# A change to a kernel

A Trainium2 kernel in raw Bass. Each change is traced through the code before it is run; then its result is given, and at the end why.

## The inputs

From the reference program:

~~~python
D_MODEL = 1024
BATCH = 1
SEQ = 256
DEPTH = 2
CTX_LEN = 256
GRID_W = 64
FOURIER_WIDTH = D_MODEL // 4
FOURIER_GROUPS = 4
FOURIER_GROUP_DIM = FOURIER_WIDTH // FOURIER_GROUPS
POOL_WINDOWS = (2, 4, 8, 16)
POOL_WIDTH = D_MODEL // 4
POOL_GROUP_DIM = POOL_WIDTH // len(POOL_WINDOWS)
HEAD_DIM = 64
Q_WIDTH = D_MODEL // 2
N_HEADS = Q_WIDTH // HEAD_DIM
N_KV_HEADS = N_HEADS // 4
GQA_GROUP = N_HEADS // N_KV_HEADS
KV_WIDTH = N_KV_HEADS * HEAD_DIM
ROPE_THETA = 10000.0
ROPE_AX_FREQS = HEAD_DIM // 4
Q_BLOCK = 128
N_BRANCHES = 3
OFF_P = FOURIER_WIDTH
OFF_Q = OFF_P + POOL_WIDTH
OFF_K = OFF_Q + Q_WIDTH
OFF_V = OFF_K + KV_WIDTH
OFF_G = OFF_V + KV_WIDTH
IN_COLS = OFF_G + N_BRANCHES * D_MODEL
PEER_HEADS = 8
PEER_KEYS = 128
PEER_EXPERTS = PEER_KEYS * PEER_KEYS
PEER_TOPK = 16
PEER_KEY_DIM = 128
PEER_QDIM = 2 * PEER_KEY_DIM
PEER_CHUNK = 128
EPS = 1e-6
MIX_WIDTH = 2 * D_MODEL
BLOCK = 128
SWA_HEADS = (MIX_WIDTH // 4) // HEAD_DIM
SWA_WINDOW = 128
def setup_inputs(seed=0):
    out = dict(first_inputs(seed))
    for name, value in second_inputs(seed + 1).items():
        if name != "x":
            out[name + "_2"] = value
    return out
def setup_inputs(seed=0):
    import zlib
    import numpy as np
    out = dict(_drawn_inputs(seed))
    spreads = {}
    factors = {'ctx': 2.732,
     'norm_mix': 4.743,
     'pool_scale': 6.209,
     'q_norm': 8.0,
     'k_norm': 8.0,
     'norm_ffn': 3.415,
     'swa_sinks_2': 8.0,
     'ssm_norm_w_2': 3.658,
     'norm_xq_w_2': 8.0,
     'norm_mem_w_2': 8.0}
    for name, (base, spread) in spreads.items():
        noise = np.random.default_rng([zlib.crc32(name.encode()), seed]).standard_normal(out[name].shape)
        drawn = base * np.exp(spread * noise) if base else spread * noise
        out[name] = jnp.asarray(drawn.astype(out[name].dtype))
    for name, factor in factors.items():
        out[name] = (out[name] * factor).astype(out[name].dtype)
    return out
~~~

## The kernel

This version passes the check below. Parts that the changes do not touch are left out, as marked.

~~~python
from contextlib import ExitStack
from itertools import islice
import numpy as np
import concourse.bass as bass
from concourse import mybir
from concourse.alu_op_type import AluOpType as ALU
ACT = mybir.ActivationFunctionType
F32 = mybir.dt.float32
U32 = mybir.dt.uint32
I32 = mybir.dt.int32
AX = mybir.AxisListType.X
P = 128
# ... lines 13 to 15 left out
DEPTH = 2
# ... lines 17 to 38 left out
class Signal:
    def __init__(self, nc, name):
        self.sem = nc.alloc_semaphore(name)
        self.total = 0
        self.base = 0
        self.watch = None
    def one(self, by=1):
        self.total += by
        return self.sem, by
    def at(self, n):
        if self.watch:
            self.watch(n)
        return self.sem, self.base + n
    def now(self):
        return self.sem, self.total
# ... lines 54 to 89 left out
def build_kernel(nc, io, out):
# ... lines 91 to 101 left out
    gate_rows = area("gate_rows", 4 * DM)
# ... lines 103 to 122 left out
    step_v, step_a = signal("step_v"), signal("step_a")
# ... lines 124 to 130 left out
    spread_f, spread_d = signal("spread_f"), signal("spread_d")
# ... lines 132 to 142 left out
    def open_stage():
        for s in every:
            s.base = s.total
    def chain(eng, step, ins):
        ins.then_inc(*step.one())
        eng.wait_ge(*step.now())
# ... lines 149 to 248 left out
    for n_load, (_, _, load_parts) in enumerate(plan):
# ... lines 250 to 258 left out
        landing.append(landed[slot].now())
    memory_kv = nc.dram_tensor("memory_kv", (DEPTH, P, 2, 2048), F32).ap()
    fallen_dram = nc.dram_tensor("fallen_rows", (DEPTH, 8, 256), F32).ap()
    acs_dram = nc.dram_tensor("acs_rows", (DEPTH, 16, 256), F32).ap()
# ... lines 263 to 271 left out
    def issue_loads(sp, small=iter(()), each=4):
# ... lines 273 to 299 left out
    def release(signal_=None):
        used.append((signal_ or products).now())
# ... lines 302 to 368 left out
    def run_guest(work, tensor, vector, scalar, sync):
        block = work.block
        start = meeting.total
# ... lines 372 to 404 left out
    def setup_stage():
# ... lines 406 to 434 left out
        def vector(dve):
            dve.memset(columns, 0.0).then_inc(*step_v.one())
            dve.wait_ge(*step_v.now())
# ... lines 438 to 444 left out
        with nc.Block() as block:
# ... lines 446 to 450 left out
            def _(pe):
                pe.wait_ge(*packs_loaded.now())
# ... lines 453 to 478 left out
    def small_loads(sp):
# ... lines 480 to 485 left out
        for l in range(DEPTH):
            for j, name in enumerate(("q_norm", "k_norm")):
                yield sp.dma_start(head_gain[:, (2 * l + j) * HD:(2 * l + j + 1) * HD],
                                   io[name][l:l + 1, :].broadcast_to([P, HD])).then_inc(*small_loaded.one(16))
        r = 0
        for name in ("swa_sinks_2", "b_forget_2", "dt_bias_2", "a_log_2", "d_skip_2"):
            w = io[name].shape[1]
            for l in range(DEPTH):
                yield sp.dma_start(small_rows[:, r:r + w], io[name][l:l + 1, :].broadcast_to([P, w])).then_inc(*small_loaded.one(16))
                r += w
    def load_beside(sp):
        load_inputs(sp)
        small_queue.append(small_loads(sp))
        sp.wait_ge(*loaded.now())
# ... lines 500 to 506 left out
    def await_small(sp):
        rest_of_small(sp)
        issue_loads(sp)
        sp.wait_ge(*small_loaded.now())
# ... lines 511 to 518 left out
    def ada_bias(l, j0, j1, ns):
        c0 = where["ada_b"][0] + 48 * l
        return columns[:, c0 + j0:c0 + j1].unsqueeze(2).broadcast_to([P, j1 - j0, ns])
    def make_gain(dve, l, which, ns):
        m, name = ((1, "norm_mix"), (4, "norm_ffn"))[which]
        g = columns[:, where[name][0] + 8 * l:where[name][0] + 8 * l + 8]
        chain(dve, step_v, dve.scalar_tensor_tensor(
            out=gains[which][:, :, 0:ns], in0=mods_v[:, 8 * m:8 * m + 8, 0:ns], scalar=1.0,
            in1=g.unsqueeze(2).broadcast_to([P, 8, ns]), op0=ALU.add, op1=ALU.mult))
# ... lines 528 to 716 left out
        chain(dve, step_v, dve.tensor_tensor(out=mods_v[:, j0:j1, 0:1], in0=raw[:, j0:j1, 0:1],
                                             in1=ada_bias(1, j0, j1, 1), op=ALU.add))
# ... lines 719 to 880 left out
    def linear_stage(jobs, beside=None, sync=None, ahead=None):
# ... lines 882 to 943 left out
        def vector(dve):
# ... lines 945 to 949 left out
            for g, (job, it, e) in enumerate(groups):
# ... lines 951 to 956 left out
                if isinstance(dst, tuple):
# ... lines 958 to 964 left out
                    else:
# ... lines 966 to 968 left out
                        dve.wait_ge(*read_v.now())
# ... lines 970 to 1014 left out
    def branch_stage(l, s):
        open_stage()
        units = range(2)
        turned_f = mixed[:, 2048 * s:2048 * s + 1024].rearrange("p (u n) -> p u n", u=2)
        pooled = mixed[:, 2048 * s + 1024:2048 * s + 1536].rearrange("p (u n) -> p u n", u=2)
        def tensor(pe):
            for u, ch in enumerate(units):
# ... lines 1022 to 1034 left out
            for u, ch in enumerate(units):
                yield 2 * len(units) + 2 * u + 1
# ... lines 1037 to 1042 left out
        def vector(dve):
            for u in range(len(units)):
# ... lines 1045 to 1047 left out
            for u, ch in enumerate(units):
                yield 4.0
                dve.wait_ge(*products.at(2 * len(units) + 2 * u + 1))
                dve.tensor_copy(four_t[s][:, ch, :], psum[:, 2 * u, 0:256]).then_inc(*read_v.one())
        def scalar(act):
            for u in range(len(units)):
# ... lines 1054 to 1056 left out
            for u, ch in enumerate(units):
                yield 2 * len(units) + 2 * u + 2
                act.wait_ge(*products.at(2 * len(units) + 2 * u + 2))
# ... lines 1060 to 1067 left out
    def rotate_work(l, tiles, base, cos, sin, axes, gains):
# ... lines 1069 to 1075 left out
        def vector(dve):
            for t in tiles:
# ... lines 1078 to 1080 left out
                h0 = 10 - n
                xh = x.rearrange("p (h d) -> p h d", d=HD)
                yield 5.0
                if gains:
                    a = work[0].rearrange("p (h d) -> p h d", d=HD)[:, h0:10, :]
                    chain(dve, step_v, dve.tensor_tensor(out=a, in0=xh, in1=xh, op=ALU.mult))
                    chain(dve, step_v, dve.tensor_reduce(stats[:, h0:10], a, AX, ALU.add))
                    inverse_root(dve, stats[:, 10 + h0:20], stats[:, h0:10], stats[:, 24:24 + 3 * n], HD)
                    chain(dve, step_v, dve.tensor_tensor(
                        out=xh, in0=xh, in1=stats[:, 10 + h0:20].unsqueeze(2).broadcast_to([P, n, HD]), op=ALU.mult))
                    q_gain, k_gain = (head_gain[:, (2 * l + j) * HD:(2 * l + j + 1) * HD] for j in range(2))
                    if h0 == 0:
                        q = x[:, 0:512]
                        chain(dve, step_v, dve.tensor_tensor(
                            out=q.rearrange("p (h d) -> p h d", d=HD) if t < 2 else paired(dst[:, 0:512]),
                            in0=q.rearrange("p (h d) -> p h d", d=HD) if t < 2 else halves(q),
                            in1=q_gain.unsqueeze(1).broadcast_to([P, 8, HD]) if t < 2 else
                            q_gain.unsqueeze(1).unsqueeze(1).broadcast_to([P, 2, 4, HD]), op=ALU.mult))
                    yield 5.0
                    k_dst = (x if t < 2 else dst)[:, 512:640].rearrange("p (h d) -> p h d", d=HD)
                    chain(dve, step_v, dve.tensor_tensor(out=k_dst, in0=xh[:, n - 2:n, :],
                                                         in1=k_gain.unsqueeze(1).broadcast_to([P, 2, HD]), op=ALU.mult))
                if t < 2:
                    a, b = work[0], work[1]
                    c, s = cos[:, t, :], sin[:, t, :]
                    chain(dve, step_v, dve.tensor_tensor(out=a.rearrange("p (h d) -> p h d", d=HD), in0=xh,
                                                         in1=c.unsqueeze(1).broadcast_to([P, 10, HD]), op=ALU.mult))
# ... lines 1108 to 1110 left out
                    for side in range(2):
                        chain(dve, step_v, dve.tensor_tensor(
                            out=bv[:, :, :, side, :], in0=xv[:, :, :, 1 - side, :],
                            in1=sv[:, :, side, :].unsqueeze(1).broadcast_to([P, 10, axes, f]), op=ALU.mult))
# ... lines 1115 to 1119 left out
    def attention_stage(units, temps, wide, filler=(), sync=None):
        open_stage()
        deep = 2 if host[0] or filler else 3
        n = len(units)
# ... lines 1124 to 1166 left out
        def tensor(pe):
            filling, done = fill(pe), 0
            for i in range(n + 3):
                if i < n:
                    u = units[i]
# ... lines 1172 to 1180 left out
                if 0 <= i - 2 < n:
# ... lines 1182 to 1189 left out
                    for k in range(units[j]["keys"] // P):
                        mm = pe.transpose(psum[:, deep + j % 2, k * P:k * P + P], p_buf[j % 3][:, k * P:k * P + P], ident)
                    mm.then_inc(*products.one())
                if i >= 3:
# ... lines 1194 to 1198 left out
                    kt = units[j]["keys"] // P
                    for mk in units[j]["outputs"]:
# ... lines 1201 to 1206 left out
        def vector(dve):
            for i in range(n + 4):
                if i < n:
                    u = units[i]
# ... lines 1211 to 1214 left out
                    if u.get("aside"):
                        u["aside"](dve)
# ... lines 1217 to 1232 left out
                if 1 <= i <= n:
                    j = i - 1
                    keys = units[j]["keys"]
                    total, extra, inv = (soft[:, 4 * (j % 3) + q:4 * (j % 3) + q + 1] for q in (1, 2, 3))
                    dve.wait_ge(*ready_a.at(j + 1))
                    if units[j].get("sink") is not None:
                        chain(dve, step_v, dve.tensor_tensor(out=total, in0=total, in1=extra, op=ALU.add))
                    if hosted():
                        dve.reciprocal(inv, total).then_inc(*ready_v.one())
                        continue
                    chain(dve, step_v, dve.reciprocal(inv, total))
                    dve.tensor_scalar(p_buf[j % 3][:, 0:keys], p_buf[j % 3][:, 0:keys], inv, None,
                                      ALU.mult).then_inc(*ready_v.one())
                if i >= 4 and not hosted():
                    j = i - 4
                    dve.wait_ge(*products.at(nth_product(j, 2)))
                    for mk in units[j]["outputs"]:
                        ins = dve.tensor_copy(mk["dst"], product(j, mk))
                    ins.then_inc(*read_v.one())
        def scalar(act):
            emptying, done = empty(act), 0
            for i in range(n + 4 if hosted() else n + 2):
# ... lines 1255 to 1257 left out
                if i < n:
                    u = units[i]
# ... lines 1260 to 1264 left out
                    neg, total, extra = (soft[:, 4 * (i % 3) + q:4 * (i % 3) + q + 1] for q in range(3))
# ... lines 1266 to 1268 left out
                    act.activation(p_buf[i % 3][:, 0:keys], src, ACT.Exp, bias=neg, accum_out=total).then_inc(*ready_a.one())
                if hosted() and 1 <= i <= n:
                    j = i - 1
                    probs = p_buf[j % 3][:, 0:units[j]["keys"]]
                    act.wait_ge(*ready_v.at(divided(j)))
                    act.activation(probs, probs, ACT.Copy, scale=soft[:, 4 * (j % 3) + 3:4 * (j % 3) + 4]).then_inc(*scaled.one())
                if 2 <= i < n + 2:
                    j = i - 2
                    keys = units[j]["keys"]
# ... lines 1278 to 1282 left out
                if hosted() and i >= 4:
# ... lines 1284 to 1286 left out
                    for mk in units[j]["outputs"]:
# ... lines 1288 to 1290 left out
    def merge_stage(l, s, part="all", place=None, beside=None):
# ... lines 1292 to 1299 left out
        units, gate_at, branch_at = [], [], []
        count = 0
        for job in jobs:
            gates, branches = job[2:]
            units += [(job, t) for t in tiles]
# ... lines 1305 to 1335 left out
        def scalar(act):
            for q, ((_, _, gates, _), _) in enumerate(units):
# ... lines 1338 to 1344 left out
        def vector(dve):
            others = beside(dve) if beside else iter(())
            for q, ((cb, br, gates, branches), t) in enumerate(units):
# ... lines 1348 to 1371 left out
                dve.wait_ge(*read_v.now())
# ... lines 1373 to 1388 left out
    def keys_stage(l, s):
# ... lines 1390 to 1427 left out
        def vector(dve):
# ... lines 1429 to 1443 left out
            dve.wait_ge(*step_v.now())
# ... lines 1445 to 1470 left out
        if l == 0:
            lifted_free[s] = products.now()
# ... lines 1473 to 1480 left out
    def sixteen(dve, searches):
        last = [None] * len(searches)
        for part in range(5):
            for i, (values, indices, src) in enumerate(searches):
# ... lines 1485 to 1494 left out
                last[i] = step_v.now()
    def search_work(dve, t, by_pairs=False):
        cand = [search_area(t)[:, CANDIDATES * i:CANDIDATES * i + CANDIDATES] for i in range(2)]
        both = search_area(t)[:, 0:2 * CANDIDATES].rearrange("p (i n) -> p i n", i=2)
        for h in range(0, PEER_HEADS, 2):
# ... lines 1500 to 1502 left out
            dve.wait_ge(*step_v.now())
            sides = best[:, 2 * h:2 * h + 4, :].rearrange("p (i s) k -> p i s k", s=2)
            for a0, n, width, c0 in ((0, 4, 16, 0), (4, 12, 4, 64)):
                a = sides[:, :, 0, a0:a0 + n].unsqueeze(3).broadcast_to([P, 2, n, width])
                b = sides[:, :, 1, 0:width].unsqueeze(2).broadcast_to([P, 2, n, width])
                dve.tensor_tensor(out=both[:, :, c0:c0 + n * width].rearrange("p i (a b) -> p i a b", a=n), in0=a, in1=b,
                                  op=ALU.add).then_inc(*step_v.one())
            dve.wait_ge(*step_v.now())
            sixteen(dve, [(top[:, 16 * g:16 * g + 16], pos_u[:, 16 * g:16 * g + 16], cand[g - h]) for g in (h, h + 1)])
            if by_pairs and h < PEER_HEADS - 2:
                dve.wait_ge(*step_v.now())
# ... lines 1514 to 1528 left out
        chain(dve, step_v, dve.tensor_tensor(out=first, in0=first, in1=scratch_u, op=ALU.max))
        chain(dve, step_v, dve.tensor_scalar(rough, first, 4.0, None, ALU.mult))
        chain(dve, step_v, dve.scalar_tensor_tensor(out=rough, in0=first, scalar=12.0, in1=rough, op0=ALU.add, op1=ALU.min))
        chain(dve, step_v, dve.scalar_tensor_tensor(out=second, in0=rough, scalar=-4.0, in1=pos, op0=ALU.mult, op1=ALU.add))
    def pair_indices(dve, t, h):
# ... lines 1534 to 1536 left out
        known = step_v.now()
        last = [None, None]
        def step(i, ins):
            ins.then_inc(*step_v.one())
            last[i] = step_v.now()
        places(dve, pos_u[:, cols], pair_u[0], pair_f[0], pair_f[1])
        last = [step_v.now()] * 2
        for i in range(2):
            dve.wait_ge(*last[i])
            step(i, dve.tensor_tensor(out=hot[i].rearrange("p (j r) -> p j r", r=16),
                                      in0=pair_f[i].unsqueeze(2).broadcast_to([P, 2 * TOPK, 16]),
                                      in1=iota16.unsqueeze(1).broadcast_to([P, 2 * TOPK, 16]), op=ALU.is_equal))
        dve.wait_ge(*known)
        for i in range(2):
# ... lines 1551 to 1553 left out
            step(i, dve.tensor_tensor(out=eq4, in0=eq4, in1=keys.unsqueeze(2).broadcast_to([P, 2, TOPK, 16]), op=ALU.mult))
# ... lines 1555 to 1558 left out
        chain(dve, step_v, dve.scalar_tensor_tensor(out=side_f, in0=gathered_i[0], scalar=128.0, in1=gathered_i[1],
                                                    op0=ALU.mult, op1=ALU.add))
# ... lines 1561 to 1563 left out
    def last_picks(l, t, after):
        open_stage()
        def vector(dve):
            pair_indices(dve, t, PEER_HEADS - 2)
            dve.wait_ge(*step_v.now())
# ... lines 1569 to 1575 left out
    def softmax_work(t):
        def vector(dve):
            tv = top.rearrange("p (h k) -> p h k", k=TOPK)
            chain(dve, step_v, dve.tensor_reduce(spare[:, 0:8], tv, AX, ALU.max))
            dve.tensor_tensor(out=tv, in0=tv, in1=spare[:, 0:8].unsqueeze(2).broadcast_to([P, 8, TOPK]),
# ... lines 1581 to 1586 left out
            chain(dve, step_v, dve.tensor_tensor(out=gv, in0=gv, in1=spare[:, 16:24].unsqueeze(2).broadcast_to([P, 8, TOPK]),
# ... lines 1588 to 1593 left out
    def topk_stage(l, t):
# ... lines 1595 to 1599 left out
        def vector(dve):
            if t % 2:
                if stored.total:
                    dve.wait_ge(*stored.now())
                for i, _ in enumerate(search_work(dve, t)):
                    yield 2.6 if i % 3 == 2 else 2.2
                dve.wait_ge(*step_v.now())
# ... lines 1607 to 1609 left out
            for side in range(2):
                yield 3.6
                eq = hot.rearrange("p (j r) -> p j r", r=16)
                step(dve, dve.tensor_tensor(out=eq, in0=(side_f, second_f)[side].unsqueeze(2).broadcast_to([P, PICKS, 16]),
                                            in1=iota16.unsqueeze(1).broadcast_to([P, PICKS, 16]), op=ALU.is_equal))
                eq4 = hot.rearrange("p (h j r) -> p h j r", h=PEER_HEADS, r=16)
                keys = best_i.rearrange("p (h s) k -> p h s k", s=2)[:, :, side, :]
                step(dve, dve.tensor_tensor(out=eq4, in0=eq4, in1=keys.unsqueeze(2).broadcast_to([P, PEER_HEADS, TOPK, 16]),
# ... lines 1618 to 1635 left out
    class RowWork:
        def __init__(self, block, s, scratch):
            self.block, self.s = block, s
            self.first = rows_used.total
# ... lines 1640 to 1675 left out
        def keep(self, dve, t):
            dve.tensor_copy(kept_row, mixed_v[:, t, :]).then_inc(*kept.one())
            dve.wait_ge(*kept.now())
# ... lines 1679 to 1767 left out
    def experts_stage(s, gelu_row, guests, sync=None, follows=None):
        first, picked0 = rows_used.total, 2 * gather_count[0]
# ... lines 1770 to 1792 left out
        with nc.Block(no_gpsimd_drain=follows is not None) as block:
# ... lines 1794 to 1809 left out
            def _(sp):
                issue_loads(sp)
                if stored.total:
                    sp.wait_ge(*stored.now())
        rows_used.total += PICKS * 4
# ... lines 1815 to 1827 left out
    def first_attention(s):
# ... lines 1829 to 1835 left out
        units = []
        for t in tiles:
            for half in range(2):
                for c in range(4):
                    rows = slice(64 * half, 64 * half + 64)
                    span = slice((t % 2) * P, (t % 2) * P + P)
                    units.append(dict(
# ... lines 1843 to 1846 left out
        attention_stage(units, sims_area[:, 0:7 * wide], wide)
# ... lines 1848 to 1966 left out
    acs_places = [(0, 4, gate_rows[:, 3072:4096]), (4, 4, proj2[:, 0, 1280:2304]), (8, 4, proj2[:, 1, 1280:2304]),
                  (12, 2, proj2[:, 0, 0:512]), (14, 2, proj2[:, 1, 0:512])]
    acs_spread = [dst[:, 256 * i:256 * i + 256] for _, n, dst in acs_places for i in range(n)]
# ... lines 1970 to 1974 left out
    def await_memory():
        open_stage()
        def scalar(act):
            act.wait_ge(*loaded.now())
# ... lines 1979 to 1981 left out
    def memory_products(l):
# ... lines 1983 to 1990 left out
        evicted = read_a.now()
# ... lines 1992 to 1995 left out
    def small_work(l):
# ... lines 1997 to 2002 left out
        def bc(v, n):
            return v.unsqueeze(1).broadcast_to([P, 2, n])
# ... lines 2005 to 2011 left out
            step(dve.tensor_tensor(out=z[:, :, 8:24], in0=dt_raw, in1=bc(dt_bias[l], 16), op=ALU.add))
            step(dve.tensor_scalar(r, z, -1.0, None, ALU.mult))
            dve.tensor_tensor(out=e, in0=z, in1=r, op=ALU.min).then_inc(*ready_v.one())
            dve.wait_ge(*ready_a.at(2))
            step(dve.tensor_scalar(r, e, 2.0, None, ALU.add))
            step(dve.reciprocal(s, r))
            step(dve.tensor_tensor(out=r, in0=e, in1=s, op=ALU.mult))
            step(dve.tensor_tensor(out=s, in0=r, in1=r, op=ALU.mult))
            step(dve.tensor_scalar(acc, s, 1.0 / 19, None, ALU.mult))
            for odd in (17, 15, 13, 11, 9, 7, 5, 3):
                step(dve.scalar_tensor_tensor(out=acc, in0=acc, scalar=1.0 / odd, in1=s, op0=ALU.add, op1=ALU.mult))
            step(dve.scalar_tensor_tensor(out=acc, in0=acc, scalar=1.0, in1=r, op0=ALU.add, op1=ALU.mult))
            step(dve.tensor_scalar(acc, acc, 2.0, None, ALU.mult))
            step(dve.scalar_tensor_tensor(out=softened, in0=z, scalar=0.0, in1=acc, op0=ALU.max, op1=ALU.add))
            step(dve.tensor_scalar(z[:, :, 0:8], softened[:, :, 0:8], -1.0, None, ALU.mult))
            dve.tensor_tensor(out=decays, in0=softened[:, :, 8:24], in1=bc(a_row, 16), op=ALU.mult).then_inc(*ready_v.one())
            step(dve.memset(raw_conv[:, :, 0:3], 0.0))
            for c in range(12):
                dst = conv[:, c, :]
                step(dve.tensor_scalar(dst, raw_conv[:, c, 0:256], columns[:, cw + c:cw + c + 1],
                                       columns[:, cb + c:cb + c + 1], ALU.mult, ALU.add))
                for k in range(1, 4):
                    ins = dve.scalar_tensor_tensor(out=dst, in0=raw_conv[:, c, k:k + 256],
                                                   scalar=columns[:, cw + 12 * k + c:cw + 12 * k + c + 1],
                                                   in1=dst, op0=ALU.mult, op1=ALU.add)
                    if k < 3:
                        step(ins)
                ins.then_inc(*ready_v.one())
                if c >= 2:
                    finish(dve, c - 2)
            finish(dve, 10)
            finish(dve, 11)
            dve.wait_ge(*read_a.at(4))
            for _ in rotate(dve):
                pass
            dve.wait_ge(*products.at(products_before + 1))
            step(dve.tensor_copy(cum_f, psum[:, banks[0], 0:16].rearrange("p (t h) -> p t h", t=2)))
            step(dve.tensor_copy(acs, psum[:, banks[1], 0:32].rearrange("p (t h) -> p t h", t=2)))
            dve.tensor_copy(fallen_rows[0:8, :], psum[0:8, banks[0], 256:512]).then_inc(*step_v.one())
            dve.tensor_copy(acs_rows[0:16, :], psum[0:16, banks[1], 256:512]).then_inc(*step_v.one())
        def finish(dve, c):
            dve.wait_ge(*ready_a.at(2 + c + 1))
            dve.wait_ge(*ready_v.at(2 + c + 1))
            dve.scalar_tensor_tensor(out=conv[:, c, :], in0=tanh[c % 4], scalar=1.0, in1=conv[:, c, :],
                                     op0=ALU.add, op1=ALU.mult).then_inc(*read_v.one())
        def scalar(act):
            act.activation(a_row, a_log[l], ACT.Exp).then_inc(*ready_a.one())
            act.wait_ge(*ready_v.at(1))
            act.activation(e, e, ACT.Exp).then_inc(*ready_a.one())
            yield
            for c in range(12):
                act.wait_ge(*ready_v.at(2 + c + 1))
                if c >= 4:
                    act.wait_ge(*read_v.at(c - 3))
                act.activation(tanh[c % 4], conv[:, c, :], ACT.Tanh).then_inc(*ready_a.one())
                yield
        def tensor(pe, banks):
            pe.wait_ge(*ready_v.at(2))
            for bank, src, n in ((banks[0], z[:, :, 0:8], 8), (banks[1], decays, 16)):
                for t in range(2):
                    for k in range(2):
                        pe.matmul(psum[:, bank, n * t:n * t + n], upper[:, k, t * P:t * P + P], src[:, k, :],
                                  start=k == 0, stop=k == 1)
            for bank, src, n in ((banks[0], softened[:, :, 0:8], 8), (banks[1], decays, 16)):
                for k in range(2):
                    mm = pe.matmul(psum[0:n, bank, 256:512], src[:, k, :], upper[:, k, :], start=k == 0, stop=k == 1)
            mm.then_inc(*products.one())
        return vector, scalar, tensor
    def second_attention(l):
        qa_t = heads[:, 0:1024].rearrange("p (c t) -> p c t", c=4)
        ka_t = heads[:, 1024:1280]
        qb_t = heads[:, 1280:2304].rearrange("p (c t) -> p c t", c=4)
        kb_t = heads[:, 2304:3328].rearrange("p (c t) -> p c t", c=4)
        groups = []
        for t in range(2):
            span = slice(t * P, t * P + P)
            groups.append(([mixed_v[:, t, c * P:c * P + P] for c in range(4)], [(0, 512, qa_t[:, :, span], HD ** -0.5)]))
            groups.append(([mixed_v[:, t, 512:640]], [(0, 128, ka_t[:, span], 1.0)]))
            groups.append(([proj2[:, t, 1280 + c * P:1408 + c * P] for c in range(4)], [(0, 512, qb_t[:, :, span], HD ** -0.5)]))
            groups.append(([proj2[:, t, 1792 + c * P:1920 + c * P] for c in range(4)], [(0, 512, kb_t[:, :, span], 1.0)]))
# ... lines 2092 to 2111 stand in the diff
            for half in range(2):
                for c in range(4):
                    rows = slice(64 * half, 64 * half + 64)
                    h = 4 * half + c
                    units.append(dict(
                        keys=seen, scores=[(qa_t[rows, c, t * P:t * P + P], ka_t[rows, 0:seen])], mask=band[:, t, 0:seen],
                        sink=sinks[l][:, h:h + 1],
                        outputs=[dict(values=lambda k, half=half: proj2[:, k, 640 + 64 * half:704 + 64 * half],
                                      p0=0, np=128, c0=0, w=64, turned=False, dst=y_v[:, t, h * 64:h * 64 + 64])]))
        for t in range(2):
            seen = P * (t + 1)
            for h in range(8):
                rows = slice(64 * (h % 2), 64 * (h % 2) + 64)
                units.append(dict(
                    keys=seen, scores=[(qb_t[rows, h // 2, t * P:t * P + P], kb_t[rows, h // 2, 0:seen])],
                    mask=fox_mask[t][:, h, :], shift=cum_f[:, t, h:h + 1],
# ... lines 2128 to 2141 stand in the diff
        open_stage()
        cb = heads[:, 0:768].rearrange("p (g n) -> p g n", g=2)
        decay = [heads[:, 768 + 384 * i:1152 + 384 * i] for i in range(2)]
        kernel_ = [heads[:, 1536 + 384 * i:1920 + 384 * i] for i in range(2)]
        by_head = x_rows.rearrange("p t (h d) -> p t h d", d=64)
        dt_by_head = x_dt.rearrange("p t (h d) -> p t h d", d=64)
        order = [(0, 0), (0, 1), (1, 0), (1, 1), (0, 2), (1, 2), (0, 3), (1, 3)]
        def summed(h):
            return h + 3
        def first_half(pe):
            for n, (t, i) in enumerate(order[:4]):
                pe.wait_ge(*gated.at(n + 1))
                for q in range(4):
                    mm = pe.transpose(psum[:, 4 + n, q * P:q * P + P], y_v[:, t, (4 * i + q) * P:(4 * i + q + 1) * P], ident)
                mm.then_inc(*filled.one())
                yield
            for b in range(2):
                w = take(pe, ("w_out2", l, b, 0))
                for t in range(2):
                    if b == 0:
                        pe.wait_ge(*emptied.at(2 * t + 2))
                    elif t == 0:
                        pe.wait_ge(*emptied.at(4))
                    for k in range(KD):
                        mm = pe.matmul(psum[:, 4 + 2 * b + t, :], y_t[:, k, t * P:t * P + P], w[:, k, :],
                                       start=k == 0, stop=k == KD - 1)
                        if k == KD - 1:
                            mm.then_inc(*filled.one())
                            if t == 1:
                                release(filled)
                        yield
        def tensor(pe):
            others = first_half(pe)
            for g in range(2):
                pe.matmul(psum[:, g, 0:256], conv[:, 8 + g, 0:128], conv[:, 10 + g, :], start=True, stop=True)
                pe.matmul(psum[:, g, 256:384], conv[:, 8 + g, 128:256], conv[:, 10 + g, 128:256],
                          start=True, stop=True).then_inc(*products.one())
            for h in range(16):
                m = kernel_[h % 2]
                pe.wait_ge(*ready_v.at(h + 1))
                if h % 8 == 0:
                    pe.wait_ge(*read_v.at(2 + h // 4))
                xs = [x_dt[:, t, h * 64:h * 64 + 64] for t in range(2)]
                c0 = 64 * (h % 8)
                pe.matmul(psum[:, 0, c0:c0 + 64], m[:, 0:128], xs[0], start=True, stop=True)
                pe.matmul(psum[:, 1, c0:c0 + 64], m[:, 128:256], xs[0], start=True, stop=False)
                pe.matmul(psum[:, 1, c0:c0 + 64], m[:, 256:384], xs[1], start=False, stop=True).then_inc(*products.one())
                for _ in range(1 if h < 4 else 0 if h < 5 else 3):
                    next(others, None)
            for _ in others:
                pass
        def scale_rows(dve, dst, by, g):
            chain(dve, step_v, dve.tensor_tensor(out=dst[:, :, 8 * g:8 * g + 8, :], in0=by_head[:, :, 8 * g:8 * g + 8, :],
                                                 in1=by.unsqueeze(3).broadcast_to([P, 2, 8, 64]), op=ALU.mult))
        def with_steps(dve, g):
            scale_rows(dve, dt_by_head, softened[:, :, 8 + 8 * g:16 + 8 * g], g)
        def with_skip(dve, g):
            scale_rows(dve, by_head, d_skip[l][:, 8 * g:8 * g + 8].unsqueeze(1).broadcast_to([P, 2, 8]), g)
        def rows_of(dve, g):
            dve.wait_ge(*products.at(summed(8 * g + 7)))
            for t in range(2):
                y = y_v[:, t, 1024 + 512 * g:1536 + 512 * g]
                dve.tensor_tensor(out=y, in0=psum[:, t, :], in1=x_rows[:, t, 512 * g:512 * g + 512],
                                  op=ALU.add).then_inc(*read_v.one())
            dve.wait_ge(*read_v.now())
            for t in range(2):
                _, y, _, th = gate_piece(4 + 2 * g + t)
                dve.scalar_tensor_tensor(out=y, in0=th, scalar=HALVED, in1=y, op0=ALU.mult, op1=ALU.mult)\
                   .then_inc(*gated.one())
        def add_half(dve, b):
            for t in range(2):
                dve.wait_ge(*filled.at(5 + 2 * b + t))
                x = stream[:, t, 512 * b:512 * b + 512]
                dve.tensor_tensor(out=x, in0=psum[:, 4 + 2 * b + t, :], in1=x, op=ALU.add).then_inc(*step_v.one())
        def vector(dve):
            with_steps(dve, 0)
            for g in range(2):
                dve.wait_ge(*products.at(g + 1))
                dve.tensor_tensor(out=cb[:, g, 0:256], in0=psum[:, g, 0:256], in1=upper[:, 0, :], op=ALU.mult).then_inc(*step_v.one())
                dve.tensor_tensor(out=cb[:, g, 256:384], in0=psum[:, g, 256:384], in1=upper[:, 1, 128:256],
                                  op=ALU.mult).then_inc(*read_v.one())
            dve.wait_ge(*step_v.now())
            dve.wait_ge(*read_v.now())
# ... lines 2225 to 2259 left out
        def scalar(act):
# ... lines 2261 to 2265 left out
            act.wait_ge(*spread_d.now())
# ... lines 2267 to 2293 left out
    def second_layer(l):
# ... lines 2295 to 2325 left out
        linear_stage([([("w_mq_2", l, b)], "scaled", [0, 1, 2, 3], lambda k, _: turned_s[0][:, k, :],
                       lambda c, b=b: (q_t[:, 4 * b + c, :], 256 ** -0.5)) for b in range(2)],
                     sync=lambda sp: sp.wait_ge(*loaded.now()), ahead=roots_ahead())
        units = []
        for t in range(2):
            for h in range(4):
                units.append(dict(
# ... lines 2333 to 2336 left out
        attention_stage(units, turned[:, 0:1792], 256)
        linear_stage([([("w_mo_2", l, b)], "rows", [0, 1], lambda k, t: o_t[:, k, t * P:t * P + P],
                       ("add", None, 512 * b)) for b in range(2)])
    def final_stage():
        open_stage()
        gain = lifted[:, 0:DM]
        def sync(sp):
            sp.dma_start(gain, io["final_norm_w_2"].rearrange("(a d) -> a d", a=1).broadcast_to([P, DM]))\
# ... lines 2345 to 2348 left out
            sp.wait_ge(*stored.now())
# ... lines 2350 to 2389 left out
~~~

## The check

Each version is built for the chip and then run in the instruction-level simulator with its race detector on. The run must end, and the outputs must be finite and agree with the reference within bounds. A version can fail by a data race, a semaphore race, a deadlock, NaN or inf, wrong values, a read of memory that it has not written, or a refusal by the build. The simulator fills memory that was never written with NaN and refuses most reads of bytes that still belong to an earlier tile. The race detector takes semaphore waits and drains, with what follows from them, as order. Queue order serves between TensorE's matmuls and transposes, except in the row-tile case below; on another engine it does not order a compute instruction's write after an earlier compute instruction's read, whatever the distance. It also counts as data races, when nothing orders them, two engines on one PSUM bank and 32-partition quadrant, reads included; two matmuls from different row tiles of one tiling mode into one bank and quadrant; and two Pool instructions in which different Q7 cores both read or both write the same 16 partitions, the cores being counted from each operand's start partition. A wait on an engine's compute instruction covers its earlier compute instructions. Most reads of SBUF or PSUM bytes last written under another tensor's name are refused, padding included.

## Change 1, to the kernel above

~~~diff
--- before.py
+++ after.py
@@ -2092,20 +2092,20 @@
         def rows_to_dram(sp):
             sp.dma_start(fallen_dram[l], fallen_rows[0:8, :]).then_inc(*rows_out.one(16))
             sp.dma_start(acs_dram[l], acs_rows[0:16, :]).then_inc(*rows_out.one(16))
+        def spread_rows(sp):
             sp.wait_ge(*rows_out.now())
             sp.dma_start(fox_mask[1], fallen_dram[l:l + 1].broadcast_to([P, 8, 256])).then_inc(*spread_f.one(16))
             sp.dma_start(fox_mask[0], fallen_dram[l:l + 1, :, 0:P].broadcast_to([P, 8, P])).then_inc(*spread_f.one(16))
+            for h0, n, dst in acs_places:
+                sp.dma_start(dst.rearrange("p (h t) -> p h t", h=n), acs_dram[l:l + 1, h0:h0 + n, :].broadcast_to([P, n, 256]))\
+                  .then_inc(*spread_d.one(16))
         def add_mask(dve, t):
             own = slice(P * t, P * t + P)
             dve.wait_ge(*rows_spread)
             chain(dve, step_v, dve.tensor_tensor(out=fox_mask[t][:, :, own], in0=fox_mask[t][:, :, own],
                                                  in1=causal[:, t, own].unsqueeze(1).broadcast_to([P, 8, P]), op=ALU.add))
-        def spread_acs(sp):
-            for h0, n, dst in acs_places:
-                sp.dma_start(dst.rearrange("p (h t) -> p h t", h=n), acs_dram[l:l + 1, h0:h0 + n, :].broadcast_to([P, n, 256]))\
-                  .then_inc(*spread_d.one(16))
         turn_stage(groups, rows_to_dram)
-        rows_spread = spread_f.now()
+        rows_spread = (spread_f.sem, spread_f.total + 32)
         units = []
         for t in range(2):
             seen = P * (t + 1)
@@ -2128,14 +2128,14 @@
                     outputs=[dict(values=lambda k, h=h: proj2[:, k, 2304 + 64 * h:2368 + 64 * h],
                                   p0=0, np=128, c0=0, w=64, turned=False, dst=y_v[:, t, 512 + h * 64:576 + h * 64])]))
         for t in range(2):
-            units[4 + 6 * t]["aside"] = lambda dve, t=t: add_mask(dve, t)
+            units[8 + 5 * t]["aside"] = lambda dve, t=t: add_mask(dve, t)
         def store(b):
             def to_gates(act, t, src):
                 cols = min(512, W2_TOKEN_COLS - 512 * b)
                 return act.activation(proj2[:, t, 512 * b:512 * b + cols], src[:, 0:cols], ACT.Copy, scale=roots[:, t:t + 1])
             return to_gates
         attention_stage(units, turned[:, 2048:3840], 256, [(("w_in2", l, b), range(2), normed, store(b)) for b in W2_LAST],
-                        spread_acs)
+                        spread_rows)
     x_rows = turned[:, 0:2048].rearrange("p (t d) -> p t d", t=2)
     x_dt = turned[:, 2048:4096].rearrange("p (t d) -> p t d", t=2)
     def ssm_stage(l, y_t):
~~~

### Trace

1. The diff, hunk by hunk.
 - Hunk 1a: `rows_to_dram` keeps the two stores that increment `rows_out`. The `rows_out` wait and the two `fox_mask` spreads move to `spread_rows`.
 - Hunk 1b: the `acs_places` loop of `spread_acs` joins `spread_rows`, after the fox spreads.
 - Hunk 1c: `rows_spread` becomes `(spread_f.sem, spread_f.total + 32)`.
 - Hunk 2a: the asides move from units 4 and 10 to units 8 and 13.
 - Hunk 2b: `attention_stage` receives `spread_rows` as its sync.

2. Does the hand-written count match the increments? At l = 0, with nothing yet emitted on `spread_f`, the tuple holds 0 + 32 = 32. Later `spread_rows` emits two DMAs of `one(16)`: 16, then 32. At l = 1 the total starts at 32 and the tuple holds 64, reached by 48 and 64. `now()` returns `self.sem, self.total` without `base`, and so does the tuple. The target is therefore what `now()` would give after both spreads. The Trainium skill's page on DMA says that a completion adds a full 16 and that partial counts prove nothing; 32 needs both transfers in full, so the shared semaphore is harmless here.

3. Are the DRAM rows landed before they are read? The stores are emitted in the turn stage: `rows_out` rises by 32. In attention the first instruction of `spread_rows` is `sp.wait_ge(*rows_out.now())`, evaluated after both `one(16)` calls: 32 at l = 0, 64 at l = 1. Queue order on SP would not suffice, but this wait precedes the fox reads of `fallen_dram` and also the reads of `acs_dram`. The layer index `l` separates the DRAM rows of the two layers.

4. Are the asides early enough? The first unit loop gives 2 tiles × 2 halves × 4 = 16 units, 0 to 15. The fox units for t = 0 are 16 to 23, for t = 1 they are 24 to 31. Aside t = 0 runs at DVE trip 8 and t = 1 at trip 13. `add_mask` begins with `dve.wait_ge(*rows_spread)` and ends in `chain`, whose `step_v` wait follows the in-place add. Mask reads at trips 16 and 24 thus come 8 and 11 trips later on the same engine, behind a completed write. Indices 8 and 13 exist, and both units are sliding-window ones with their own `band` mask.

5. Can DVE at unit 8 and SP wait on each other? DVE needs the two fox spreads. Inside `spread_rows` SP waits only on `rows_out`, which the turn stage's DMAs supply without attention progress. The acs DMAs stand after the fox ones and do not delay them behind a wait. The remaining question is what SP does in the attention block before calling `sync`: a load waiting for a slot that the filler releases after unit 8 would close a cycle. Those lines of `attention_stage` and `issue_loads` are left out. The printed `release` appends `now()` values as stages are emitted; no printed line shows such a wait ahead of `sync`.

6. Could writing `fox_mask` inside attention collide with attention buffers? Before, the spreads were issued in the turn stage and nothing there waited for `spread_f`; the first wait was the aside at unit 4. So the mask bytes were already in flight or live from the start of attention until units 16 to 31. The new interval lies inside the old one at its front, extended only to unit 8 or 13 before the add. Scratch `turned[:, 2048:3840]` gains no new overlap by that.

7. The moved `rows_out` wait also covered the SBUF reads of `fallen_rows[0:8, :]` and `acs_rows[0:16, :]`. Those reads may now extend into attention until SP has waited. A DVE or ACT write there before unit 8 would race if it shared bytes with them. The definitions are left out. The printed writes are the scratch, `y_v`, `soft`, and `proj2` through `store`; no printed line places the row buffers in any of these.

8. The acs destinations: `proj2[:, t, 1280:2304]` is a turn-stage source, and its spread stayed in the same attention sync. Its consumer still has `act.wait_ge(*spread_d.now())` in the ssm stage. The spread still does not precede the point where it stood, since it now follows the `rows_out` wait and two more DMAs.

9. Weighing. Counts, unit indices and the DRAM read-after-write all agree. The riskiest new access is the DVE add on `fox_mask` against a spread issued in the same block, closed by `dve.wait_ge(*rows_spread)` at 32 and 64. What remains is the unseen placement of the row buffers and the SP order before `sync`. The forecast is a pass; a data race on the row buffers or a hang would be the likeliest failures.

Verdict before the run: it passes the check (chance of passing: 80 in 100).

### Result

The version passed the check. It also gave the right result on a Trainium2 chip.

## Why change 1 passed

A near version failed with a data race:

~~~text
RaceCondition: Single-core race (core 0)
READ(gate_rows) without proper synchronization with prior op WRITE(gate_rows) that updates spread_f to 64, but this READ only waited on spread_f >= 32. The prior op is SDMA packets on HWDGE queue of SP (qSPDynamicHW) engines 0,1,2,3,4,5,6,7,8,9,10,11,12,13,14,15 (#176 on engine 0).
Prior Instruction I-29753 :  SP DMACopy out=[dt.float32@gate_rows_set+2048:[[4096, 128], [128, 8], [1, 128]]] in=[dt.float32@fallen_rows_set+2048:[[0, 128], [256, 8], [1, 128]]] queue=qSPDynamicHW mode=Copy oob_is_err=True cce_op=AluOpType.bypass single_packet=False ant_dge_precooked=True  update:S[spread_f]+=16
[cut]
~~~

From that version to this one:

~~~diff
--- before.py
+++ after.py
@@ -2106,5 +2106,5 @@
                                                  in1=causal[:, t, own].unsqueeze(1).broadcast_to([P, 8, P]), op=ALU.add))
         turn_stage(groups, rows_to_dram)
-        rows_spread = spread_f.at(32)
+        rows_spread = (spread_f.sem, spread_f.total + 32)
         units = []
         for t in range(2):
~~~

The easiest place to break is the count on which `add_mask` waits, because `rows_spread` is now formed before `spread_rows` emits its DMAs. The code keeps it right with `(spread_f.sem, spread_f.total + 32)`. Each layer adds two `one(16)`, so the total is 0 at the first layer and 32 at the second. The targets are 32 and 64, and each needs both spreads of its own layer. The Trainium skill's DMA page says that only the full 16 per DMA means the data has landed.

The near version had `spread_f.at(32)`, which returns `self.base + n`. Its message names an SP copy from `fallen_rows` at offset 2048, which is 8 × 256, the second layer's rows. The copy writes 128 columns for each of 8 heads, the `fox_mask[0]` spread, and brings `spread_f` to 64, while the read waited only for 32. So `base` was evidently 0 there, and the first layer's two spreads already met that wait. Why `base` was 0 lies in left-out lines; likely `spread_f` is not in `every`. The reader is not printed; likely it is the add in `add_mask`.

The DRAM side holds through `sp.wait_ge(*rows_out.now())`, which stands before every read of `fallen_dram` and `acs_dram`.

The trace in hindsight. The forecast was right. Step 2 decided it: it worked out targets of 32 and 64 and saw that the tuple, like `now()`, leaves out `base`, the point on which the near version failed. Step 5 (SP's order before `sync`), step 6 (what the turn stage waits for) and step 7 (where the row buffers lie) rested on left-out lines; step 8 took up only the 1280:2304 destinations and not `proj2[:, 0, 0:512]` and `proj2[:, 1, 0:512]` in `acs_places`. The simulator pass settles for this build that no hang and no reported race came from them. The chip's right result is a separate observation and does not prove that ordering is present.

To carry over. When a wait's target is formed before the DMAs that will meet it are emitted, and the semaphore is reused across layers, compute the target for the second layer too, and check whether the helper counts from `base` or from the running `total`.
